# A change to a kernel

A Trainium2 kernel in Tile. Each change is traced through the code before it is run; then its result is given, and at the end why.

## The inputs

From the reference program:

~~~python
D_MODEL = 2048
BATCH = 1
SEQ = 256
DEPTH = 1
HY_WIDTH = D_MODEL // 2
ATT_WIDTH = D_MODEL - HY_WIDTH
HY_ORDER = 2
HY_SHORT = 3
HY_EMB = 33
HY_BANDS = (HY_EMB - 1) // 2
HY_FFN = 64
HY_DIRS = 2
HY_TARGET = 1e-2
HY_FAST_DECAY = 0.3
HY_SLOW_DECAY = 1.5
HEAD_DIM = 128
N_HEADS = ATT_WIDTH // HEAD_DIM
N_KV_HEADS = 2
Q_PER_KV = N_HEADS // N_KV_HEADS
KV_WIDTH = N_KV_HEADS * HEAD_DIM
ROPE_THETA = 10000.0
ROPE_AXIS_DIM = HEAD_DIM // 2
GRID_W = 64
Q_BLOCK = 128
IN_WIDTH = (HY_ORDER + 1) * HY_WIDTH + ATT_WIDTH + 2 * KV_WIDTH
N_EXPERTS = 16
EXPERT_FF = 1536
CAPACITY_FACTOR = 2
NORM_EPS = 1e-6
DN_ALPHA = (2 * DEPTH) ** 0.25
DN_BETA = (8 * DEPTH) ** -0.25
kernel_name = "hymba_hyena_gqa_axial_ec_moe_deepnorm"
~~~

The reference program's inputs, by name, type and shape:

~~~text
x: float32 [1, 256, 2048]
w_in: float32 [2048, 4608]
b_in: float32 [4608]
hy_conv_w: float32 [3, 3072]
hy_conv_b: float32 [3072]
hy_ffn_w1: float32 [33, 64]
hy_ffn_b1: float32 [64]
hy_sin_f1: float32 [64]
hy_ffn_w2: float32 [64, 64]
hy_ffn_b2: float32 [64]
hy_sin_f2: float32 [64]
hy_ffn_w3: float32 [64, 4096]
hy_decay: float32 [2, 2, 1024]
hy_skip: float32 [2, 1024]
q_norm: float32 [128]
k_norm: float32 [128]
g_hy: float32 [1024]
g_attn: float32 [1024]
w_out: float32 [2048, 2048]
ln1_g: float32 [2048]
ln1_b: float32 [2048]
w_router: float32 [2048, 16]
b_router: float32 [16]
w_gate: float32 [16, 2048, 1536]
w_up: float32 [16, 2048, 1536]
w_down: float32 [16, 1536, 2048]
ln2_g: float32 [2048]
ln2_b: float32 [2048]
~~~

## The kernel

This version passes the check below. Parts that the changes do not touch are left out, as marked.

~~~python
import itertools
import math
from contextlib import ExitStack
import numpy as np
import concourse.bass as bass
import concourse.tile as tile
from concourse import mybir
F32 = mybir.dt.float32
FR = mybir.dt.float32r
AF = mybir.ActivationFunctionType
ALU = mybir.AluOpType
AX = mybir.AxisListType
D = 2048
L = 256
KD = D // 128
HW = 1024
NCT = HW // 128
NH = 8
E = 16
FF = 1536
CAP = 32
EPS = 1e-6
ALPHA = 2.0 ** 0.25
SLOT = 3072
OUT_CHUNKS = [(0, 384), (384, 384), (768, 384), (1152, 384), (1536, 256), (1792, 256)]
# ... lines 26 to 37 stand in the diff
    i = np.arange(128)
    tau = i + 0.5
    k = np.stack([i, 255 - i])
    th = 2.0 * math.pi * (k + 0.5) / 512.0
    ang = tau[:, None, None] * th[None]
# ... lines 43 to 48 left out
    f4 = np.float32
    inv = f4(1.0) / (f4(10000.0) ** (np.arange(0, 64, 2, dtype=f4) / f4(64)))
    tok = np.arange(L)
    rang = np.concatenate([(tok // 64).astype(f4)[:, None] * inv, (tok % 64).astype(f4)[:, None] * inv], 1)
    rc, rs = np.cos(rang), np.sin(rang)
    rc2 = np.concatenate([rc, rc], 1).reshape(2, 128, 128).transpose(1, 0, 2)
    rs2 = np.concatenate([-rs, rs], 1).reshape(2, 128, 128).transpose(1, 0, 2)
    t = np.linspace(0.0, 1.0, L, dtype=f4)
    nt = -t[l]
    mix = [cf, sf, fc, fs, ic, si, nt, rc2, rs2]
    mix = np.concatenate([m.reshape(128, -1).astype(f4) for m in mix], 1)
    w = f4(2.0 * math.pi) * np.arange(L, dtype=f4)[:, None] / f4(L)
    f = np.linspace(1e-4, 15, 16, dtype=f4)[None]
    emb = np.concatenate([t[:, None], np.cos(f * w), -np.sin(f * w)], 1).astype(f4)
    embt = emb[l.T.reshape(-1)].T
    sel = np.zeros((128, 16), f4)
# ... lines 65 to 71 stand in the diff
    n = {k: np.asarray(v) for k, v in i.items()}
    x = n["x"].reshape(L, D)
    o = {}
    o["mixc"], embt, o["base"] = constants()
    o["xt"] = c(x.T.reshape(KD, 128, L).transpose(1, 0, 2))
    o["xr"] = c(x.reshape(2, 128, D).transpose(1, 0, 2))
    dei = np.concatenate([np.arange(0, 128, 2), np.arange(1, 128, 2)])
    cols = []
    qo, ko, vo = 3 * HW, 3 * HW + 1024, 3 * HW + 1280
    cols += [ko + dei, ko + 128 + dei, vo + np.arange(128), vo + 128 + np.arange(128)]
    cols += [qo + h * 128 + dei for h in range(NH)]
    qkv = np.concatenate(cols)
    hy = np.concatenate([j * HW + ct * 128 + np.arange(128) for ct in range(NCT) for j in range(3)])
    perm = np.concatenate([hy, qkv])
    w = n["w_in"][:, perm].reshape(2, 8, 128, 12, 384)
    o["win"] = c(w.transpose(3, 0, 2, 1, 4).reshape(12, 2, 128, SLOT))
    o["bqkv"] = c(n["b_in"][qkv].reshape(1, 1536))
    hp = np.zeros((128, NCT, 18), np.float32)
    for j in range(3):
        s = slice(j * HW, (j + 1) * HW)
        hp[:, :, 5 * j] = n["b_in"][s].reshape(NCT, 128).T
        for m in range(3):
            hp[:, :, 5 * j + 1 + m] = n["hy_conv_w"][m, s].reshape(NCT, 128).T
        hp[:, :, 5 * j + 4] = n["hy_conv_b"][s].reshape(NCT, 128).T
    for m in range(2):
# ... lines 97 to 104 stand in the diff
    nrm = []
    for g in (n["q_norm"], n["k_norm"]):
        nrm += [g[0::2], g[1::2], g[1::2], g[0::2]]
    o["nrm"] = c(np.concatenate(nrm).reshape(1, 512))
    ffn = np.concatenate([n["hy_ffn_w2"], n["hy_ffn_b1"][:, None], n["hy_sin_f1"][:, None],
                          n["hy_ffn_b2"][:, None], n["hy_sin_f2"][:, None]], 1)
    o["ffn"] = c(np.concatenate([ffn, ffn], 0))
    o["emb"] = c(np.concatenate([embt, n["hy_ffn_w1"]], 1))
    w3 = n["hy_ffn_w3"].reshape(64, 4, NCT, 128).transpose(2, 0, 1, 3).reshape(NCT, 64, 512)
    o["w3"] = c(np.concatenate([w3, w3], 1))
    o["dec"] = c(n["hy_decay"].reshape(4, NCT, 128).transpose(1, 0, 2).reshape(NCT, 1, 512))
    wo = n["w_out"].reshape(2, 8, 128, D)
    o["wo"] = c(np.concatenate([wo[:, :, :, a:a + b].transpose(0, 2, 1, 3).reshape(2, 128, 8 * b)
# ... lines 118 to 120 left out
    o["w_down"] = c(n["w_down"].reshape(E, 12, 128, 8, 256).transpose(0, 3, 2, 1, 4).reshape(E, 8, 128, SLOT))
    o["rows"] = c(np.stack([n["ln1_g"], n["ln1_b"], n["ln2_g"], n["ln2_b"]]).reshape(1, 4 * D))
    return o
ORDER = ["mixc", "base", "xt", "xr", "win", "bqkv", "par", "nrm", "ffn", "emb", "w3", "dec", "wo",
         "w_gate", "w_up", "w_down", "rows"]
def body(tc, a, out, upto=None):
    nc = tc.nc
    V, S, G, T, Q = nc.vector, nc.scalar, nc.gpsimd, nc.tensor, nc.sync
    main = ExitStack()
    def bcast(ap, n, off=0):
        return bass.AP(tensor=ap.tensor, offset=ap.offset + off, ap=[[0, 128], [1, n]])
    per = main.enter_context(tc.tile_pool(name="per", bufs=1, side="left"))
    ring_a = main.enter_context(tc.tile_pool(name="ra", bufs=RA, side="left"))
# ... lines 134 to 141 stand in the diff
    def slot(dt=F32):
        p = rings[state["n"] % len(rings)]
        state["n"] += 1
        return p.tile([128, SLOT], dt, name="w", tag="w")
    def bank(shape, tag="m"):
# ... lines 147 to 165 stand in the diff
    G.memset(nb, 1.0)
    def rsqrt(o, v, shape):
        G.tensor_tensor(o, v, mh[:, 0:1].to_broadcast(shape) if len(shape) == 2 else
                        mh[:, None, 0:1].to_broadcast(shape), op=ALU.pow)
    warm = wk.tile([128, 512], F32, name="warm", tag="dc", bufs=1)
    G.memset(warm, 0.0)
    pw = bank([128, 512])
# ... lines 173 to 179 stand in the diff
    xh = big(FR).rearrange("p (k t) -> p k t", t=L)
    xl = big(FR).rearrange("p (k t) -> p k t", t=L)
    wt = {}
    def load_win(i):
        wt[i] = []
        for h in range(2):
            t = slot()
            Q.dma_start(t, a["win"][i, h])
            wt[i].append(t)
    def xload(k, n, tag, bufs):
        s = wk.tile([128, 256 * n], F32, name="xs", tag=tag, bufs=bufs)
        Q.dma_start(s, a["xt"][:, k:k + n, :].rearrange("p k t -> p (k t)"))
# ... lines 192 to 207 left out
    Q.dma_start(emb, a["emb"])
    Q.dma_start(ffn, a["ffn"])
# ... lines 210 to 212 left out
    w0.append(slot())
    wpart(1, 0, 2)
    xload(12, 4, "pm", 1)
    wpart(1, 2, 2)
    wt[0] = w0
    Q.dma_start(par, a["par"])
# ... lines 219 to 235 stand in the diff
            V.scalar_tensor_tensor(t, r, -cst, t, op0=ALU.mult, op1=ALU.add)
        V.tensor_scalar(t, t, 3.1415925, -3.1415925, op0=ALU.min, op1=ALU.max)
        S.activation(dst, t, AF.Sin)
    def filter_mlp():
        p1 = bank([128, 128])
# ... lines 241 to 255 stand in the diff
    def rope_tables():
        rcs = wk.tile([128, 2, 2, 128], F32, name="rcs", tag="t2", bufs=1)
        Q.dma_start(rcs.rearrange("p z a b -> p (z a b)"), a["mixc"][:, 1538:2050])
        nrm = wk.tile([128, 512], F32, name="nrm", tag="w3", bufs=2)
        Q.dma_start(nrm, bcast(a["nrm"], 512))
        for m in range(2):
# ... lines 262 to 271 stand in the diff
    rsq = pa.tile([128, 2, NH], F32, name="rsq")
    nrsq = pa.tile([128, 2, NH], F32, name="nrsq")
    qts = {}
    def units(srcs, n, per_unit, mm):
        todo = [(t, u) for t in srcs for u in range(per_unit)]
# ... lines 277 to 287 left out
    def qkv_proj(i, box):
        ts = wt.pop(NCT + i)
        ps = [bank([128, 512], f"ip{t}") for t in range(2)]
        box.extend(ps)
        def mm(kp, h, l):
            for kk in range(2):
                k = 2 * kp + kk
                c = slice(kk * 384, (kk + 1) * 384)
                for t in range(2):
                    ts_ = slice(t * 128, (t + 1) * 128)
                    o = ps[t][:, :384]
                    T.matmul(o, xh[:, k, ts_], h[:, c], start=k == 0, stop=False)
                    T.matmul(o, xl[:, k, ts_], h[:, c], start=False, stop=False)
# ... lines 301 to 309 stand in the diff
                V.tensor_tensor(vt[:, t, i, :], ps[t][:, vs], bq[:, vs], op=ALU.add)
# ... lines 311 to 322 stand in the diff
        heads = [0, 1] if i == 0 else [0, 1] if i == 1 else [2, 3, 4] if i == 2 else [5, 6, 7]
        if m == 0:
            hs = slice(heads[0], heads[0] + n)
            V.tensor_scalar(rsq[:, :, hs], r[:, :, :n], 128.0 ** -0.5, None, op0=ALU.mult)
# ... lines 327 to 334 stand in the diff
            for z in range(2):
                V.tensor_tensor(tb[:, :n, z * 64:(z + 1) * 64], raw[:, t, :n, (1 - z) * 64:(2 - z) * 64],
                                tabs[:, m, 1, t, None, z * 64:(z + 1) * 64].to_broadcast([128, n, 64]),
                                op=ALU.mult)
            V.tensor_tensor(ta[:, :n], ta[:, :n], tb[:, :n], op=ALU.add)
# ... lines 340 to 346 stand in the diff
            for t in range(2):
                T.transpose(pt[:, t * 128:(t + 1) * 128], rot[t][:, j, :], ident)
# ... lines 349 to 355 stand in the diff
        yield
        live = []
        while gens or live:
            if gens:
                live.append(gens.pop(0))
            for g in list(live):
                if next(g, None) is None:
                    live.remove(g)
            yield
    def attend(h):
        kv = h // 4
        qT = qts.pop(h)
# ... lines 368 to 377 stand in the diff
        V.reciprocal(st[:, :, 3], st[:, :, 2])
        for t in range(2):
            V.tensor_scalar(p[:, t, :], p[:, t, :], st[:, t, 3:4], None, op0=ALU.mult)
        yield True
        pt = bank([128, 2, L])
# ... lines 383 to 406 stand in the diff
        w3 = wk.tile([128, 512], F32, name="w3", bufs=2)
        Q.dma_start(w3, a["w3"][ct])
# ... lines 409 to 419 stand in the diff
            V.tensor_tensor(hw, hw, ph[z], op=ALU.mult)
            if z == 0:
                G.memset(hw[0:1, 256:512], 0.0)
# ... lines 423 to 429 stand in the diff
                T.matmul(pe[:, p_, :], tb_[:, p_, :], pm[:, z, p_, :], start=True, stop=True)
            ev = wk.tile([128, 2, 128], F32, name="ev", bufs=1)
            S.activation(ev.rearrange("p a b -> p (a b)"), pe[:, 0, :], AF.Copy)
            od = pe[:, 1, :].rearrange("p (a b) -> p a b", a=2)
            V.tensor_tensor(gt[:, :, z, 0, :], od, ev, op=ALU.add)
            if z == 0:
                V.tensor_tensor(gt[:, :, z, 1, :], ev, od, op=ALU.subtract)
            else:
                V.tensor_tensor(gt[:, :, z, 1, :], od, ev, op=ALU.subtract)
        done.add(ct)
    def conv(u, cti, o, dcol, y):
        cs = wk.tile([128, 2, 128], F32, name="cs", bufs=2)
        V.tensor_tensor(cs[:, 0, :], u[:, 128:256], u[:, 127::-1], op=ALU.add)
        V.tensor_tensor(cs[:, 1, :], u[:, 128:256], u[:, 127::-1], op=ALU.subtract)
        yield
        pt = bank([128, 2, 128])
        for z in range(2):
            T.transpose(pt[:, z, :], cs[:, z, :], ident)
        ct = wk.tile([128, 2, 128], F32, name="cst", bufs=2)
# ... lines 449 to 487 left out
    def hy_mix(ct, os_):
        us = []
        for j in range(3):
            pd = wk.tile([128, L + 2], F32, name="pd", bufs=2)
            G.memset(pd[:, 0:L + 2:L + 1], 0.0)
            cc = lambda m: hp[:, ct, 5 * j + m:5 * j + m + 1]
            S.activation(pd[:, 1:L + 1], os_[j], AF.Identity, bias=cc(0))
            u = wk.tile([128, L], F32, name=f"u{j}", bufs=2)
            S.activation(u, pd[:, 1:L + 1], AF.Identity, bias=cc(4), scale=cc(2))
            V.scalar_tensor_tensor(u, pd[:, 0:L], cc(1), u, op0=ALU.mult, op1=ALU.add)
            V.scalar_tensor_tensor(u, pd[:, 2:L + 2], cc(3), u, op0=ALU.mult, op1=ALU.add)
            us.append(u)
        y = wk.tile([128, L], F32, name="y", bufs=1)
        yield from conv(us[0], ct, 0, hp[:, ct, 15:16], y)
        V.tensor_tensor(us[1], us[1], y, op=ALU.mult)
        y = wk.tile([128, L], F32, name="y", bufs=1)
# ... lines 504 to 511 stand in the diff
        else:
            sq = wk.tile([128, L], F32, name="sqy", bufs=1)
            G.tensor_tensor(sq, y, y, op=ALU.mult)
            G.tensor_tensor(sqh, sqh, sq, op=ALU.add)
        if ct == NCT - 1:
            token_rms(sqh, 0)
    def token_rms(sq, z):
        pr = bank([128, 2])
        for t in range(2):
# ... lines 521 to 526 stand in the diff
        for g in list(side):
            if next(g, True):
                side.remove(g)
    def first_filters():
        yield
        yield from filter_mlp()
        yield from filters(0)
    for i in range(NCT + 4):
        if i == 1:
            Q.dma_start(wt[1][1], a["win"][1, 1])
        elif i:
            load_win(i)
        if i == NCT - 1:
            rope_tables()
        if i < NCT:
            side.append(first_filters() if i == 0 else filters(i))
        box = []
        for _ in hy_proj(i, box) if i < NCT else qkv_proj(i - NCT, box):
            tick()
# ... lines 546 to 570 stand in the diff
        pc = bank([128, 2, E])
        T.matmul(pc.rearrange("p z e -> p (z e)"), ones.to_broadcast([128, 128]), gs.rearrange("p z e -> p (z e)"),
                 start=True, stop=True)
        V.tensor_copy(rb[:, 0, :], pc[:, 0, :])
        V.tensor_tensor(rb[:, 1, :], pc[:, 1, :], br, op=ALU.add)
    bs = per.tile([128, 2, 8, 6], F32, name="bs")
    pls = []
    def out_proj(half, c0, cn, ps):
        t_ = slot()
# ... lines 580 to 601 stand in the diff
                V.tensor_copy(rt, pt)
            yield
# ... lines 604 to 616 stand in the diff
        for t in range(2):
            T.matmul(pls[1][:, t, :], lt[:, t * 128:(t + 1) * 128], sel, start=t == 0, stop=False,
                     skip_group_check=True)
    for half in (0, 1):
        for ci, (c0, cn) in enumerate(OUT_CHUNKS):
            if half == 1 and ci == 0:
                while side:
# ... lines 624 to 635 stand in the diff
            if half == 1:
                while side:
                    tick()
                side.append(route_chunk(c0, cn) if ci < len(OUT_CHUNKS) - 2 else itertools.chain(
                    route_chunk(c0, cn), route_fold() if ci < len(OUT_CHUNKS) - 1 else ()))
                for q in range(c0 // 256, (c0 + cn) // 256):
                    for t in range(2):
                        V.bn_stats(bs[:, t, q, :], res[:, t, q * 256:(q + 1) * 256])
    while side:
        tick()
# ... lines 646 to 671 stand in the diff
    S.activation(aff, aff, AF.Exp)
    V.tensor_reduce(sm[:, :, 1], aff, axis=AX.X, op=ALU.add)
    V.reciprocal(sm[:, :, 2], sm[:, :, 1])
    V.tensor_tensor(aff, aff, sm[:, :, 2:3].to_broadcast([128, 2, E]), op=ALU.mult)
    for q in range(4):
        for t in range(2):
# ... lines 678 to 694 stand in the diff
    src = pf
    for i in range(4):
        V.max(m8[:, 8 * i:8 * i + 8], src)
        if i < 3:
            V.match_replace(at, m8[:, 8 * i:8 * i + 8], src, -1.0)
            src = at
    V.tensor_scalar(gtm, pf, m8[:, 31:32], None, op0=ALU.is_gt, op1=ALU.add, accum_out=nq)
    V.tensor_scalar(eqm, pf, m8[:, 31:32], None, op0=ALU.is_equal)
    V.tensor_tensor_scan(cg, gtm, gtm, 0.0, op0=ALU.add, op1=ALU.bypass)
# ... lines 704 to 710 stand in the diff
        T.matmul(psl[:, t, :], cg[:, ts_], ident[:E, :E], start=True, stop=False)
        T.matmul(psl[:, t, :], ce[:, ts_], ident[:E, :E], start=False, stop=True)
# ... lines 713 to 719 stand in the diff
    onehot(0, psl)
    V.tensor_copy(slt, psl)
    xgs = {}
    gb = None
    n_exp = E if upto is None else int(upto)
    def gather(g, k):
# ... lines 726 to 732 stand in the diff
            T.matmul(pt, xn[:, t, k * 128:(k + 1) * 128],
                     ohs[g][:, t].rearrange("p e c -> p (e c)"), start=t == 0, stop=t == 1)
        if k % 2:
# ... lines 736 to 751 stand in the diff
    accs = []
# ... lines 753 to 759 stand in the diff
            for t in range(2):
                V.tensor_tensor(acc[:, t, cs], xn[:, t, cs], p, op=ALU.mult)
# ... lines 762 to 779 stand in the diff
                    T.matmul(p[32 * j:32 * j + 32, :384], xg[:, k, c0:c0 + CAP],
# ... lines 781 to 796 stand in the diff
        g4 = pm_.tile([128, 2, 4, CAP], F32, name="g4", bufs=1)
        pt = bank([128, L])
        for t in range(2):
            V.tensor_scalar(g4[:, t], ohs[e // EG][:, t, e % EG, None, :].to_broadcast([128, 4, CAP]), aff[:, t, e:e + 1], None,
                            op0=ALU.mult)
            T.transpose(pt[:, t * 128:(t + 1) * 128], g4[:, t].rearrange("p q c -> p (q c)"), ident)
        sc = pm_.tile([128, L], F32, name="sc", bufs=2)
        S.activation(sc, pt, AF.Copy)
        if e == 0:
            init_acc()
# ... lines 807 to 813 stand in the diff
        for n in range(8):
            w = slot()
            pieces = [(0, 128), (128, 256)] if last and n == 7 else [(0, 256)]
            for a0, a1 in pieces:
                c3 = lambda v: v.rearrange("p (b c) -> p b c", c=256)[:, :, a0:a1]
                if len(pieces) > 1:
                    Q.dma_start(c3(w), c3(a["w_down"][e, n]))
                else:
                    Q.dma_start(w, a["w_down"][e, n])
                py = bank([128, L])[:, :a1 - a0]
                for c in range(3):
                    for j in range(4):
                        T.matmul(py[32 * j:32 * j + 32, :], hT[:, c, 32 * j:32 * j + 32], c3(w)[:, 3 * j + c, :],
# ... lines 827 to 829 left out
                po = bank([128, 2, L])[:, :, :a1 - a0]
# ... lines 831 to 834 left out
                if last:
                    for t in range(2):
                        V.bn_stats(bs2[:, t, n + (a0 > 0), :], acc[:, t, ds_])
                    if a1 < 256 or n < 7:
                        V.tensor_tensor(acc[:, :, ds_], acc[:, :, ds_], gb[:, None, ds_].to_broadcast([128, 2, a1 - a0]),
                                        op=ALU.mult)
            if e % EG == EG - 1 and e + 1 < E:
                for k in (2 * n, 2 * n + 1):
                    gather(e // EG + 1, k)
    for e in range(n_exp):
        if e == n_exp - 1:
            room = big().rearrange("p (z d) -> p z d", d=D)
# ... lines 847 to 878 stand in the diff
    for t in range(2):
# ... lines 880 to 886 stand in the diff
def _close(*st):
    for s in st:
        s.close()
def kernel(**inputs):
# ... lines 891 to 904 left out
~~~

## The check

Each version is built for the chip and then run in the instruction-level simulator with its race detector on. The run must end, and the outputs must be finite and agree with the reference within bounds. A version can fail by a data race, a semaphore race, a deadlock, NaN or inf, wrong values, a read of memory that it has not written, or a refusal by the build. The simulator fills memory that was never written with NaN and refuses most reads of bytes that still belong to an earlier tile. Tile gives a tile its slot at its first write; tiles of one tag take their slots in the order in which the code first writes them, while other ready work may be reordered; a deadlock over slots is found when the kernel is built.

## Change 1, to the kernel above

~~~diff
--- before.py
+++ after.py
@@ -26,12 +26,24 @@
 EG = 2
 MAGIC = 12582912.0
 KL = OUT_CHUNKS[-1][0] // 128
-RA, RB, RC_ = 3, 6, 3
+RA = 3
+RB = 4
+RD = 4
+RC_ = 2
 NSPLIT = 4
 AHEAD = 2
+XCI = 3
+XH = 0
+PRE = (0, 1, 2)
+AHD = (0,)
 FSTEP = 3
+F0 = 0
+F1 = 1
+F2 = 1
 EXTRA = 4
-HOT1, HOT2, HOT3 = 4, 6, 4
+Y2 = 2
+HOT1 = 4
+HOT2 = 14
 WARM = 3
 PI2 = [6.28125, 0.0019350051879882812, 3.0199159819e-07]
 def constants():
@@ -65,7 +77,7 @@
     for g in range(4):
         sel[32 * g + np.arange(16), np.arange(16)] = 1.0
     base = np.concatenate([np.eye(128, dtype=f4), sel, np.tile(np.arange(1, 33, dtype=f4), (128, 1)),
-                           np.ones((128, 1), f4)], 1)
+                           np.ones((128, 1), f4), np.full((128, 1), ALPHA, f4)], 1)
     return np.ascontiguousarray(mix), np.ascontiguousarray(embt), np.ascontiguousarray(base)
 def layout(i):
     c = np.ascontiguousarray
@@ -97,8 +109,7 @@
         hp[:, :, 15 + m] = n["hy_skip"][m].reshape(NCT, 128).T
     hp[:, :, 17] = n["g_hy"].reshape(NCT, 128).T
     ln = lambda v: v.reshape(KD, 128).T
-    wr = np.zeros((128, KD, 32), np.float32)
-    wr[:, :, :E] = n["w_router"].reshape(KD, 128, E).transpose(1, 0, 2)
+    wr = n["w_router"].reshape(KD, 128, E).transpose(1, 0, 2)
     o["par"] = c(np.concatenate([ln(n["ln1_g"]), ln(n["ln1_b"]), wr.reshape(128, -1),
                                  np.broadcast_to(n["b_router"], (128, E)), n["g_attn"].reshape(NH, 128).T,
                                  hp.reshape(128, -1)], 1))
@@ -134,8 +145,9 @@
     s1b = ExitStack()
     pb = s1b.enter_context(tc.tile_pool(name="pb", bufs=1, side="left"))
     s1a = ExitStack()
-    pa = s1a.enter_context(tc.tile_pool(name="pa", bufs=1, side="right"))
-    wk = s1a.enter_context(tc.tile_pool(name="wk", bufs=2, side="right"))
+    pa = s1a.enter_context(tc.tile_pool(name="pa", bufs=1, side="left"))
+    s1h = ExitStack()
+    wk = s1h.enter_context(tc.tile_pool(name="wk", bufs=2, side="right"))
     psum = main.enter_context(tc.tile_pool(name="psum", bufs=2, space=bass.MemoryType.PSUM))
     rings = [ring_a]
     state = {"n": 0}
@@ -147,19 +159,18 @@
         return psum.tile(shape, F32, name=tag, tag=tag, bufs=4 if tag == "m" else 2)
     def big(dt=F32):
         return per.tile([128, 4096], dt, name="big", tag="big", bufs=2)
-    def dump(t, cols):
-        Q.dma_start(out.rearrange("b s d -> (b s) d")[:t.shape[0], :cols], t)
-    base = per.tile([128, 177], F32, name="base")
-    par = per.tile([128, 712], F32, name="par")
+    base = per.tile([128, 178], F32, name="base")
+    par = per.tile([128, 456], F32, name="par")
     ident = base[:, 0:128]
     sel = base[:, 128:144]
     iota = base[:, 144:176]
     ones = base[:, 176:177]
+    alpha = base[:, 177:178]
     g1, b1 = par[:, 0:16], par[:, 16:32]
-    wr = par[:, 32:544].rearrange("p (k e) -> p k e", e=32)
-    br = par[:, 544:560]
-    g_att = par[:, 560:568]
-    hp = par[:, 568:712].rearrange("p (c n) -> p c n", n=18)
+    wr = par[:, 32:288].rearrange("p (k e) -> p k e", e=E)
+    br = par[:, 288:304]
+    g_att = par[:, 304:312]
+    hp = par[:, 312:456].rearrange("p (c n) -> p c n", n=18)
     mh = per.tile([128, 8], F32, name="mh")
     V.memset(mh, -0.5)
     nb = per.tile([128, 2, 2], F32, name="nb")
@@ -173,7 +184,7 @@
     for _ in range(WARM):
         T.matmul(pw, warm[:, :128], warm, start=True, stop=True)
     emb = wk.tile([33, 320], F32, name="emb", tag="w3", bufs=2)
-    ffn = pa.tile([128, 68], F32, name="ffn")
+    ffn = wk.tile([128, 68], F32, name="ffn", bufs=1)
     pre = wk.tile([128, 8], F32, name="pre", tag="y", bufs=1)
     V.memset(pre, 0.0)
     S.activation(pre, pre, AF.Sin)
@@ -219,17 +230,18 @@
     w1 = [slot(), slot()]
     Q.dma_start(w1[0], a["win"][1, 0])
     Q.dma_start(base, a["base"])
-    mixc = pa.tile([128, 1538], F32, name="mixc")
+    mixc = wk.tile([128, 1538], F32, name="mixc", bufs=1)
     Q.dma_start(mixc, a["mixc"][:, 0:1538])
     wt[1] = w1
     tab = lambda n: mixc[:, n * 256:(n + 1) * 256].rearrange("p (a b) -> p a b", a=2)
     CF, SF, FC, FS, IC, IS = [tab(n) for n in range(6)]
     NT = mixc[:, 1536:1538]
-    h2 = pa.tile([128, 128], F32, name="h2")
-    def sine(dst, ps, b, f):
-        t = wk.tile([128, 128], F32, name="sa", tag="hw", bufs=2)
-        r = wk.tile([128, 128], F32, name="sb", tag="hw", bufs=2)
-        V.tensor_scalar(t, ps, b, f, op0=ALU.add, op1=ALU.mult)
+    h2 = wk.tile([128, 2, 128], FR, name="h2", bufs=1)
+    def sine(dst, ps, b, f, n):
+        t = wk.tile([128, n], F32, name="sa", tag="hw", bufs=2)
+        r = wk.tile([128, n], F32, name="sb", tag="hw", bufs=2)
+        for i, p in enumerate(ps):
+            V.tensor_scalar(t[:, i * 128:(i + 1) * 128], p, b, f, op0=ALU.add, op1=ALU.mult)
         V.tensor_scalar(r, t, 1.0 / (2.0 * math.pi), MAGIC, op0=ALU.mult, op1=ALU.add)
         V.tensor_scalar(r, r, -MAGIC, None, op0=ALU.add)
         for cst in PI2:
@@ -241,15 +253,20 @@
         for z in range(2):
             T.matmul(p1[64 * z:64 * z + 64, :], emb[:, 256:320], emb[:, 128 * z:128 * z + 128], start=True, stop=True)
         h1 = wk.tile([128, 128], F32, name="h1", tag="dc", bufs=1)
-        sine(h1, p1, ffn[:, 64:65], ffn[:, 65:66])
-        yield
-        yield
-        yield
-        p2 = bank([128, 128])
+        sine(h1, [p1], ffn[:, 64:65], ffn[:, 65:66], 128)
+        yield
+        yield
+        yield
+        p2 = [bank([128, 128]) for _ in range(2)]
         for z in range(2):
             zs = slice(64 * z, 64 * z + 64)
-            T.matmul(p2[zs, :], ffn[zs, 0:64], h1[zs, :], start=True, stop=True)
-        sine(h2, p2, ffn[:, 66:67], ffn[:, 67:68])
+            for q in range(2):
+                T.matmul(p2[z][64 * q:64 * q + 64, :], ffn[zs, 0:64], h1[zs, :], start=True, stop=True)
+        hf = wk.tile([128, 256], F32, name="hf", tag="sqy", bufs=1)
+        sine(hf, p2, ffn[:, 66:67], ffn[:, 67:68], 256)
+        hr = h2.rearrange("p z l -> p (z l)")
+        S.activation(hr, hf, AF.Copy)
+        V.tensor_tensor(hr[64:128], hf[64:128], hr[64:128].bitcast(F32), op=ALU.subtract)
         yield
         yield
     tabs = pa.tile([128, 2, 2, 2, 128], F32, name="tabs")
@@ -262,10 +279,10 @@
             for z, tb_ in enumerate((rcs[:, 0], rcs[:, 1])):
                 gsl = nrm[:, (2 * m + z) * 128:(2 * m + z + 1) * 128]
                 G.tensor_tensor(tabs[:, m, z], tb_, gsl[:, None, :].to_broadcast([128, 2, 128]), op=ALU.mult)
-    mxh = pb.tile([128, KD, L], FR, name="mxh")
-    mxl = pb.tile([128, KD, L], FR, name="mxl")
-    sqa = pb.tile([128, L], F32, name="sqa")
-    sqh = pb.tile([128, L], F32, name="sqh")
+    mxh = [p.tile([128, KD // 2, L], FR, name="mxh") for p in (pa, pb)]
+    mxl = [p.tile([128, KD // 2, L], FR, name="mxl") for p in (pa, pb)]
+    sqa = pa.tile([128, L], F32, name="sqa")
+    sqh = pa.tile([128, L], F32, name="sqh")
     rr = per.tile([128, 2, 2], F32, name="rr")
     kT = pa.tile([128, 2, L], F32, name="kT")
     vt = pa.tile([128, 2, 2, 128], F32, name="vt")
@@ -301,9 +318,9 @@
                     T.matmul(o, xh[:, k, ts_], l[:, c], start=False, stop=k == KD - 1)
         yield from units(ts, 768, 4, mm)
     def qkv_post(i, ps):
-        bq = wk.tile([128, 384], F32, name="bq", bufs=1)
+        bq = pa.tile([128, 384], F32, name="bq", bufs=1)
         Q.dma_start(bq, bcast(a["bqkv"], 384, i * 384))
-        raw = wk.tile([128, 2, 3, 128], F32, name="raw", bufs=1)
+        raw = pa.tile([128, 2, 3, 128], F32, name="raw", bufs=1)
         for t in range(2):
             if i < 2:
                 vs = slice(256, 384) if i == 0 else slice(0, 128)
@@ -311,12 +328,12 @@
             qs = slice(0, 256) if i == 0 else slice(128, 384) if i == 1 else slice(0, 384)
             n = (qs.stop - qs.start) // 128
             V.tensor_tensor(raw[:, t, :n].rearrange("p h d -> p (h d)"), ps[t][:, qs], bq[:, qs], op=ALU.add)
-        ss = wk.tile([128, 2, 3], F32, name="ss", bufs=2)
+        ss = pa.tile([128, 2, 3], F32, name="ss", bufs=2)
         for t in range(2):
             for j in range(n):
-                jk = wk.tile([128, 128], F32, name="jk", tag="sqy", bufs=1)
+                jk = pa.tile([128, 128], F32, name="jk", bufs=1)
                 S.activation(jk, raw[:, t, j], AF.Square, accum_out=ss[:, t, j:j + 1])
-        r = wk.tile([128, 2, 3], F32, name="r", bufs=2)
+        r = pa.tile([128, 2, 3], F32, name="r", bufs=2)
         V.tensor_scalar(ss[:, :, :n], ss[:, :, :n], 1.0 / 128.0, EPS, op0=ALU.mult, op1=ALU.add)
         rsqrt(r[:, :, :n], ss[:, :, :n], [128, 2, n])
         m = 1 if i == 0 else 0
@@ -327,8 +344,8 @@
             V.tensor_scalar(nrsq[:, :, hs], r[:, :, :n], -(128.0 ** -0.5), None, op0=ALU.mult)
         rot = [None, None]
         for t in range(2):
-            ta = wk.tile([128, 3, 128], F32, name="ta", bufs=2)
-            tb = wk.tile([128, 3, 128], F32, name="tb", bufs=1)
+            ta = pa.tile([128, 3, 128], F32, name="ta", bufs=2)
+            tb = pa.tile([128, 3, 128], F32, name="tb", bufs=1)
             rot[t] = ta
             G.tensor_tensor(ta[:, :n], raw[:, t, :n], tabs[:, m, 0, t, None, :].to_broadcast([128, n, 128]),
                             op=ALU.mult)
@@ -340,7 +357,8 @@
             if m == 1:
                 for j in range(2):
                     V.tensor_scalar(ta[:, j], ta[:, j], r[:, t, j:j + 1], None, op0=ALU.mult)
-        yield
+        for _ in range(Y2):
+            yield
         gens = []
         for j in range(n):
             pt = bank([128, L])
@@ -349,7 +367,7 @@
             if m == 1:
                 dst = kT[:, j, :]
             else:
-                dst = wk.tile([128, L], F32, name="qT", bufs=3)
+                dst = pa.tile([128, L], F32, name="qT", bufs=3)
                 qts[heads[j]] = dst
                 gens.append(attend(heads[j]))
             S.activation(dst, pt, AF.Copy)
@@ -368,10 +386,10 @@
         ps = bank([128, 2, L])
         for t in range(2):
             T.matmul(ps[:, t, :], qT[:, t * 128:(t + 1) * 128], kT[:, kv, :], start=True, stop=True)
-        st = wk.tile([128, 2, 4], F32, name="st", bufs=2)
+        st = pa.tile([128, 2, 4], F32, name="st", bufs=2)
         V.tensor_reduce(st[:, :, 0], ps, axis=AX.X, op=ALU.max)
         V.tensor_tensor(st[:, :, 1], st[:, :, 0], nrsq[:, :, h], op=ALU.mult)
-        p = wk.tile([128, 2, L], F32, name="p", bufs=2)
+        p = pa.tile([128, 2, L], F32, name="p", bufs=2)
         for t in range(2):
             S.activation(p[:, t, :], ps[:, t, :], AF.Exp, bias=st[:, t, 1:2], scale=rsq[:, t, h:h + 1],
                          accum_out=st[:, t, 2:3])
@@ -383,24 +401,23 @@
         for kb in range(2):
             for t in range(2):
                 T.transpose(pt[:, kb, t * 128:(t + 1) * 128], p[:, t, kb * 128:(kb + 1) * 128], ident)
-        pT = wk.tile([128, 2, L], F32, name="pT", bufs=1)
+        pT = pa.tile([128, 2, L], F32, name="pT", bufs=1)
         S.activation(pT, pt, AF.Copy)
         yield True
         po = bank([128, L])
         for kb in range(2):
             T.matmul(po, vt[:, kb, kv, :], pT[:, kb, :], start=kb == 0, stop=kb == 1)
-        S.activation(mxh[:, 8 + h, :], po, AF.Copy, scale=g_att[:, h:h + 1])
-        V.scalar_tensor_tensor(mxl[:, 8 + h, :], po, g_att[:, h:h + 1], mxh[:, 8 + h, :].bitcast(F32),
+        S.activation(mxh[1][:, h, :], po, AF.Copy, scale=g_att[:, h:h + 1])
+        V.scalar_tensor_tensor(mxl[1][:, h, :], po, g_att[:, h:h + 1], mxh[1][:, h, :].bitcast(F32),
                                op0=ALU.mult, op1=ALU.subtract)
         if h == 0:
             S.activation(sqa, po, AF.Square)
         else:
-            sq = wk.tile([128, L], F32, name="sq", bufs=1)
+            sq = pa.tile([128, L], F32, name="sq", bufs=1)
             S.activation(sq, po, AF.Square)
             G.tensor_tensor(sqa, sqa, sq, op=ALU.add)
     def filters(ct):
-        if ct:
-            yield
+        for _ in range(F0 if ct else 0):
             yield
         gt = wk.tile([128, 2, 2, 2, 128], F32, name="gt", bufs=2)
         gts[ct] = gt
@@ -409,11 +426,19 @@
         dc = wk.tile([128, 512], F32, name="dc", bufs=1)
         Q.dma_start(dc, bcast(a["dec"], 512, ct * 512))
         S.activation(dc, dc, AF.Abs)
+        wh = wk.tile([128, 512], FR, name="wh", tag="hw", bufs=2)
+        wl = wk.tile([128, 512], FR, name="wl", tag="hw", bufs=2)
+        for _ in range(F1 if ct else 0):
+            yield
+        S.activation(wh, w3, AF.Copy)
+        G.tensor_tensor(wl, w3, wh.bitcast(F32), op=ALU.subtract)
+        for _ in range(F2 if ct else 1):
+            yield
         pm = wk.tile([128, 2, 2, L], F32, name="pm", bufs=1)
         ph = [bank([128, 512]) for _ in range(2)]
         for z in range(2):
-            zs = slice(64 * z, 64 * z + 64)
-            T.matmul(ph[z], h2[zs, :], w3[zs, :], start=True, stop=True)
+            T.matmul(ph[z], h2[:, z, :], wh, start=True, stop=False)
+            T.matmul(ph[z], h2[:, z, :], wl, start=False, stop=True)
         for z in range(2):
             hw = wk.tile([128, 512], F32, name="hw", bufs=2)
             S.activation(hw, dc, AF.Exp, scale=NT[:, z:z + 1])
@@ -423,7 +448,7 @@
             G.tensor_tensor(pm[:, 0, z], hw[:, 0:256], hw[:, 256:512], op=ALU.add)
             G.tensor_tensor(pm[:, 1, z], hw[:, 0:256], hw[:, 256:512], op=ALU.subtract)
         for z, tb_ in enumerate((FC, FS)):
-            for _ in range(FSTEP if z == 0 else 1):
+            for _ in range(FSTEP if z == 0 and ct else 1):
                 yield
             pe = bank([128, 2, L])
             for p_ in range(2):
@@ -504,8 +529,8 @@
         yield from conv(us[1], ct, 1, hp[:, ct, 16:17], y)
         V.tensor_tensor(us[2], us[2], y, op=ALU.mult)
         y = us[2]
-        S.activation(mxh[:, ct, :], y, AF.Copy, scale=hp[:, ct, 17:18])
-        V.scalar_tensor_tensor(mxl[:, ct, :], y, hp[:, ct, 17:18], mxh[:, ct, :].bitcast(F32),
+        S.activation(mxh[0][:, ct, :], y, AF.Copy, scale=hp[:, ct, 17:18])
+        V.scalar_tensor_tensor(mxl[0][:, ct, :], y, hp[:, ct, 17:18], mxh[0][:, ct, :].bitcast(F32),
                                op0=ALU.mult, op1=ALU.subtract)
         if ct == 0:
             G.tensor_tensor(sqh, y, y, op=ALU.mult)
@@ -521,6 +546,11 @@
             T.matmul(pr[:, t:t + 1], sq[:, t * 128:(t + 1) * 128], ones, start=True, stop=True)
         V.tensor_scalar(rr[:, z], pr, 1.0 / HW, EPS, op0=ALU.mult, op1=ALU.add)
         rsqrt(rr[:, z], rr[:, z], [128, 2])
+    pre = {}
+    def ahead(pool):
+        i = len(pre)
+        w = pre["w_gate", i] = pool.tile([128, SLOT], F32, name="w", tag="w")
+        Q.dma_start(w, a["w_gate"][0, i])
     gts, done = {}, set()
     side = []
     def tick():
@@ -546,25 +576,21 @@
         while len(side) > (1 if i == 0 else 0) and i < NCT + 3:
             tick()
         side.append(hy_mix(i, box) if i < NCT else qkv_post(i - NCT, box))
-    if upto == "mix":
-        while side:
-            tick()
-        token_rms(sqa, 1)
-        s1a.close()
-        for z in range(2):
-            Q.dma_start(out.rearrange("b s d -> (b s) d")[128 * z:128 * z + 128, :],
-                        mxh.rearrange("p a b -> p (a b)")[:, z * 2048:(z + 1) * 2048].bitcast(F32))
-        return _close(s1b, main)
+        if i == NCT:
+            s1h.close()
+            ring_b = main.enter_context(tc.tile_pool(name="rb", bufs=RB, side="right"))
+        elif i > NCT and i - NCT - 1 in PRE:
+            ahead(ring_b)
     res = big().rearrange("p (t d) -> p t d", t=2)
     Q.dma_start(res, a["xr"])
     for t in range(2):
         S.activation(res[:, t, :], res[:, t, :], AF.Copy, scale=ALPHA)
-    gb_ = pb.tile([128, KD, E], F32, name="gb_", tag="rt", bufs=2)
-    V.tensor_tensor(gb_, wr[:, :, :E], b1[:, :, None].to_broadcast([128, KD, E]), op=ALU.mult)
+    gb_ = pa.tile([128, KD, E], F32, name="gb_", tag="raw", bufs=1)
+    V.tensor_tensor(gb_, wr, b1[:, :, None].to_broadcast([128, KD, E]), op=ALU.mult)
     gw = wr
-    V.tensor_tensor(gw, wr, g1[:, :, None].to_broadcast([128, KD, 32]), op=ALU.mult)
+    V.tensor_tensor(gw, wr, g1[:, :, None].to_broadcast([128, KD, E]), op=ALU.mult)
     gs = pb.tile([128, 2, E], F32, name="gs")
-    V.tensor_reduce(gs[:, 0, :], gw[:, :, :E].rearrange("p k e -> p e k"), axis=AX.X, op=ALU.add)
+    V.tensor_reduce(gs[:, 0, :], gw.rearrange("p k e -> p e k"), axis=AX.X, op=ALU.add)
     V.tensor_reduce(gs[:, 1, :], gb_.rearrange("p k e -> p e k"), axis=AX.X, op=ALU.add)
     rb = per.tile([128, 2, E], F32, name="rb")
     def router_consts():
@@ -580,22 +606,22 @@
         Q.dma_start(t_[:, :8 * cn], a["wo"][half, :, 8 * c0:8 * (c0 + cn)])
         def mm(kp, h, l):
             for kk in range(2):
-                k = 8 * half + 2 * kp + kk
+                k = 2 * kp + kk
                 c = slice(kk * cn, (kk + 1) * cn)
                 first, last = kp + kk == 0, kp == 3 and kk == 1
                 for t in range(2):
                     ts_ = slice(t * 128, (t + 1) * 128)
                     o = ps[t][:, :cn]
-                    T.matmul(o, mxh[:, k, ts_], h[:, c], start=first, stop=False)
-                    T.matmul(o, mxl[:, k, ts_], h[:, c], start=False, stop=False)
-                    T.matmul(o, mxh[:, k, ts_], l[:, c], start=False, stop=last)
+                    T.matmul(o, mxh[half][:, k, ts_], h[:, c], start=first, stop=False)
+                    T.matmul(o, mxl[half][:, k, ts_], h[:, c], start=False, stop=False)
+                    T.matmul(o, mxh[half][:, k, ts_], l[:, c], start=False, stop=last)
         yield from units([t_], 2 * cn, 4, mm)
     def route_chunk(c0, cn):
         for k in range(c0 // 128, (c0 + cn) // 128):
             pt = bank([128, L])
             for t in range(2):
                 T.transpose(pt[:, t * 128:(t + 1) * 128], res[:, t, k * 128:(k + 1) * 128], ident)
-            rt = pb.tile([128, L], F32, name="rt", bufs=2)
+            rt = spare[:, k % 3]
             if k % 2 or k >= KL:
                 S.activation(rt, pt, AF.Copy)
             else:
@@ -604,13 +630,13 @@
             if k == 0:
                 pls.append(bank([128, L]))
             if k < KL:
-                T.matmul(pls[0][32 * (k % 4):32 * (k % 4) + 32, :], gw[:, k, :], rt, start=k < 4, stop=k >= KL - 4)
+                T.matmul(pls[0][32 * (k % 4):32 * (k % 4) + 32, :], par[:, 32 + E * k:64 + E * k], rt, start=k < 4, stop=k >= KL - 4)
                 continue
             for t in range(2):
-                T.matmul(pls[1][:, t, :], rt[:, t * 128:(t + 1) * 128], gw[:, k, :E], start=False, stop=k == KD - 1,
+                T.matmul(pls[1][:, t, :], rt[:, t * 128:(t + 1) * 128], gw[:, k, :], start=False, stop=k == KD - 1,
                          skip_group_check=True)
     def route_fold():
-        lt = pb.tile([128, L], F32, name="lt", tag="rt", bufs=2)
+        lt = spare[:, 3]
         S.activation(lt, pls[0], AF.Copy)
         yield
         pls.append(bank([128, 2, E]))
@@ -624,12 +650,19 @@
                     tick()
                 token_rms(sqa, 1)
                 s1a.close()
-                ring_b = main.enter_context(tc.tile_pool(name="rb", bufs=RB, side="right"))
+                ring_d = main.enter_context(tc.tile_pool(name="rd", bufs=RD, side="right"))
             ps = [bank([128, 512], f"ip{t}") for t in range(2)]
             for _ in out_proj(half, c0, cn, ps):
                 tick()
             if half == 0 and ci == 1:
                 router_consts()
+            if half == 0 and ci in AHD:
+                ahead(ring_b)
+            if half == XH and ci == XCI:
+                room = big()
+                spare = room[:, SLOT:].rearrange("p (n t) -> p n t", t=L)
+                extra = pre["w_up", EXTRA] = room[:, :SLOT]
+                Q.dma_start(extra, a["w_up"][0, EXTRA])
             for t in range(2):
                 rs_ = res[:, t, c0:c0 + cn]
                 V.scalar_tensor_tensor(rs_, ps[t][:, :cn], rr[:, half, t:t + 1], rs_, op0=ALU.mult, op1=ALU.add)
@@ -646,26 +679,28 @@
     s1b.close()
     pm_ = main.enter_context(tc.tile_pool(name="pm", bufs=1, side="left"))
     ring_c = main.enter_context(tc.tile_pool(name="rc", bufs=RC_, side="left"))
-    rings[:] = [ring_b] * RB + [ring_c] * RC_ + [ring_a] * RA
-    state["n"] = 0
-    extra = big()[:, :SLOT]
-    Q.dma_start(extra, a["w_up"][0, EXTRA])
-    def moments(bs):
-        mv = per.tile([128, 5, 2], F32, name="mv", bufs=2)
+    rings[:] = [ring_b] * RB + [ring_d] * RD + [ring_a] * RA + [ring_c] * RC_
+    state["n"] = len(pre) - 1
+    def moments(bs, pre=None):
+        mv = per.tile([128, 6, 2], F32, name="mv", bufs=2)
         for t in range(2):
             V.bn_aggr(mv[:, 0:2, t], bs[:, t])
         V.tensor_scalar(mv[:, 2], mv[:, 1], EPS, None, op0=ALU.add)
         G.tensor_tensor(mv[:, 3], mv[:, 2], mh[:, 0:2], op=ALU.pow)
+        if pre:
+            pre(mv)
         V.scalar_tensor_tensor(mv[:, 4], mv[:, 0], -1.0, mv[:, 3], op0=ALU.mult, op1=ALU.mult)
         return mv
     pg = pls[1]
     xn = res
     aff = per.tile([128, 2, E], F32, name="aff")
-    mv = moments(bs)
+    def center(mv):
+        V.tensor_scalar(mv[:, 5], mv[:, 0], -1.0, None, op0=ALU.mult)
+        for t in range(2):
+            V.scalar_tensor_tensor(aff[:, t], rb[:, 0], mv[:, 5, t:t + 1], pg[:, t], op0=ALU.mult, op1=ALU.add)
+    mv = moments(bs, center)
     for t in range(2):
-        V.scalar_tensor_tensor(aff[:, t], rb[:, 0], mv[:, 4, t:t + 1], rb[:, 1], op0=ALU.mult, op1=ALU.add)
-    for t in range(2):
-        V.scalar_tensor_tensor(aff[:, t], pg[:, t], mv[:, 3, t:t + 1], aff[:, t], op0=ALU.mult, op1=ALU.add)
+        V.scalar_tensor_tensor(aff[:, t], aff[:, t], mv[:, 3, t:t + 1], rb[:, 1], op0=ALU.mult, op1=ALU.add)
     sm = per.tile([128, 2, 3], F32, name="sm")
     V.tensor_reduce(sm[:, :, 0], aff, axis=AX.X, op=ALU.max)
     V.tensor_tensor(aff, aff, sm[:, :, 0:1].to_broadcast([128, 2, E]), op=ALU.subtract)
@@ -678,17 +713,17 @@
             cs = slice(q * 512, (q + 1) * 512)
             S.activation(xn[:, t, cs], res[:, t, cs], AF.Identity, bias=mv[:, 4, t:t + 1], scale=mv[:, 3, t:t + 1])
     hot = bank([128, 512], "ip0")
-    def warm_up(n):
+    def warm_up(n, src):
         for _ in range(n):
-            T.matmul(hot, ident, par[:, :512], start=True, stop=True)
-    warm_up(HOT1)
+            T.matmul(hot[:, :256], ident, src, start=True, stop=True)
+    warm_up(HOT1, spare[:, (KD - 1) % 3])
     pf = bank([E, L])
     for t in range(2):
         T.transpose(pf[:, t * 128:(t + 1) * 128], aff[:, t, :], ident)
-    at = pm_.tile([E, L], F32, name="at", tag="h", bufs=2)
-    gtm = pm_.tile([E, L], F32, name="gtm", tag="h", bufs=2)
-    eqm = pm_.tile([E, L], F32, name="eqm", tag="hT", bufs=2)
-    cg = pm_.tile([E, L], F32, name="cg", tag="hT", bufs=2)
+    at = pm_.tile([E, L], F32, name="at", tag="h")
+    gtm = pm_.tile([E, L], F32, name="gtm", tag="g4")
+    eqm = pm_.tile([E, L], F32, name="eqm", tag="hT")
+    cg = pm_.tile([E, L], F32, name="cg", tag="xg")
     ce = pm_.tile([E, L], F32, name="ce", tag="sc", bufs=2)
     m8 = pm_.tile([E, 32], F32, name="m8")
     nq = pm_.tile([E, 1], F32, name="nq")
@@ -704,7 +739,7 @@
     V.tensor_tensor_scan(ce, eqm, eqm, nq[:, 0:1], op0=ALU.add, op1=ALU.bypass)
     G.tensor_tensor(cg, cg, gtm, op=ALU.mult)
     V.tensor_tensor(ce, ce, eqm, op=ALU.mult)
-    warm_up(HOT2)
+    warm_up(HOT2, par[:, :256])
     psl = bank([128, 2, E])
     for t in range(2):
         ts_ = slice(t * 128, (t + 1) * 128)
@@ -713,7 +748,7 @@
     slt = pm_.tile([128, 2, E], F32, name="slt")
     ohs = {}
     def onehot(g, src):
-        oh = ohs[g] = pm_.tile([128, 2, EG, CAP], F32, name="oh", bufs=3)
+        oh = ohs[g] = pm_.tile([128, 2, EG, CAP], F32, name="oh", bufs=2)
         for t in range(2):
             V.tensor_tensor(oh[:, t], iota[:, None, :].to_broadcast([128, EG, CAP]),
                             src[:, t, EG * g:EG * (g + 1), None].to_broadcast([128, EG, CAP]), op=ALU.is_equal)
@@ -726,7 +761,7 @@
         if k == 0:
             if g:
                 onehot(g, slt)
-            xgs[g] = pm_.tile([128, KD, EG * CAP], F32, name="xg", tag="xg", bufs=2)
+            xgs[g] = pm_.tile([128, KD, EG * CAP], F32, name="xg", tag="xg")
         xg = xgs[g]
         pt = bank([128, EG * CAP])
         for t in range(2):
@@ -736,16 +771,14 @@
             S.activation(xg[:, k, :], pt, AF.Identity, bias=b1[:, k:k + 1], scale=g1[:, k:k + 1])
         else:
             V.tensor_scalar(xg[:, k, :], pt, g1[:, k:k + 1], b1[:, k:k + 1], op0=ALU.mult, op1=ALU.add)
-    def row_tiles(r0, fill):
-        rows = pm_.tile([128, D // 2], F32, name="rows", tag="xg", bufs=2)
-        lead = pm_.tile([128, 128], F32, name="lead", bufs=1)
-        V.memset(lead, fill)
+    def row_tiles(r0):
+        rows = slot()
         for z in range(4):
-            G.dma_start(rows[32 * z:32 * z + 1, :], a["rows"][:, r0 * D + z * 1024:r0 * D + (z + 1) * 1024])
+            G.dma_start(rows[32 * z:32 * z + 1, :1024], a["rows"][:, r0 * D + z * 1024:r0 * D + (z + 1) * 1024])
         def chunk(z, q, tag="m"):
             p = bank([128, 512], tag)
             p0 = 64 * z + 32 * (q // 2)
-            T.matmul(p, lead[p0:p0 + 1, :], rows[p0:p0 + 1, q % 2 * 512:q % 2 * 512 + 512], start=True, stop=True,
+            T.matmul(p, alpha[p0:p0 + 1, :].to_broadcast([1, 128]), rows[p0:p0 + 1, q % 2 * 512:q % 2 * 512 + 512], start=True, stop=True,
                      tile_position=(p0, 0))
             return p
         return chunk
@@ -753,7 +786,7 @@
     def init_acc():
         acc = big().rearrange("p (t d) -> p t d", t=2)
         accs.append(acc)
-        chunk = row_tiles(0, ALPHA)
+        chunk = row_tiles(0)
         for q in range(4):
             cs = slice(q * 512, (q + 1) * 512)
             p = chunk(0, q)
@@ -762,18 +795,17 @@
             p = chunk(1, q)
             for t in range(2):
                 V.tensor_tensor(acc[:, t, cs], acc[:, t, cs], p, op=ALU.add)
-    def proj(e, nm, tag, pre=None):
+    def proj(e, nm, tag, step=None):
         xg = xgs[e // EG]
         c0 = (e % EG) * CAP
         p = bank([128, 512], tag)
         for s in range(8):
-            if e == 0 and nm == "w_up" and s == EXTRA:
-                w = extra
-            else:
+            w = pre.pop((nm, s), None)
+            if w is None:
                 w = slot()
                 Q.dma_start(w, a[nm][e, s])
-            if pre:
-                pre(s)
+            if step:
+                step(s)
             for kk in range(2):
                 k = 2 * s + kk
                 for j in range(4):
@@ -781,16 +813,16 @@
                              w[:, kk * FF + j * 384:kk * FF + (j + 1) * 384], start=k == 0, stop=k == KD - 1)
         return p[:, :384]
     def expert(e):
-        pre = None
+        step = None
         if e == 0:
             for k in range(2):
                 gather(0, k)
-            def pre(s):
+            def step(s):
                 for k in (2 * s + 2, 2 * s + 3):
                     if k < KD:
                         gather(0, k)
-        pg_ = proj(e, "w_gate", "ip0", pre)
-        h = pm_.tile([128, 384], F32, name="h", bufs=2)
+        pg_ = proj(e, "w_gate", "ip0", step)
+        h = pm_.tile([128, 384], F32, name="h")
         S.activation(h, pg_, AF.Silu)
         pu_ = proj(e, "w_up", "ip1")
         V.tensor_tensor(h, h, pu_, op=ALU.mult)
@@ -807,7 +839,7 @@
         pt = bank([128, 3, 128])
         for c in range(3):
             T.transpose(pt[:, c, :], h[:, c * 128:(c + 1) * 128], ident)
-        hT = pm_.tile([128, 3, 128], F32, name="hT", bufs=2)
+        hT = pm_.tile([128, 3, 128], F32, name="hT")
         S.activation(hT, pt, AF.Copy)
         acc = accs[0]
         last = e == n_exp - 1
@@ -847,32 +879,29 @@
             st, gb = room[:, 0], room[:, 1]
             rw = slot(FR)[:, :D]
             G.memset(st, 0.0)
-            for z in range(3):
-                Q.dma_start(st[32 * z:32 * z + 2, :], a["rows"].rearrange("o (r d) -> (o r) d", d=D)[2:4, :])
+            for p0, r0, rn in ((0, 2, 2), (2, 2, 1), (32, 2, 2)):
+                Q.dma_start(st[p0:p0 + rn, :], a["rows"].rearrange("o (r d) -> (o r) d", d=D)[r0:r0 + rn, :])
             S.activation(rw, st, AF.Copy)
             V.tensor_tensor(rw[32:34], st[32:34], rw[32:34].bitcast(F32), op=ALU.subtract)
-            pick = pm_.tile([2, 128], F32, name="pick")
-            V.tensor_copy(pick, ident[0:2, 0:1].to_broadcast([2, 128]))
             for q in range(4):
                 p = bank([128, 512])
-                T.matmul(p, pick, st[0:2, q * 512:(q + 1) * 512], start=True, stop=True)
+                T.matmul(p, ident[0:2, 0:1].to_broadcast([2, 128]), st[0:2, q * 512:(q + 1) * 512], start=True, stop=True)
                 S.activation(gb[:, q * 512:(q + 1) * 512], p, AF.Copy)
-            nb = pm_.tile([128, 2, 66], F32, name="nb")
+            nb = pm_.tile([128, 2, 34], F32, name="nb", tag="oh", bufs=2)
             V.memset(nb, 0.0)
             V.memset(nb[:, :, 1:34:32], 1.0)
             bs2 = pm_.tile([128, 2, 9, 6], F32, name="bs2")
         expert(e)
     acc = accs[0]
-    warm_up(HOT3)
     mv = moments(bs2)
     V.tensor_tensor(acc[:, :, D - 128:], acc[:, :, D - 128:], gb[:, None, D - 128:].to_broadcast([128, 2, 128]),
                     op=ALU.mult)
     nh = pm_.tile([128, 2], FR, name="nh")
     V.tensor_copy(nh, mv[:, 4])
     V.tensor_copy(nb[:, :, 0:33:32], nh.bitcast(F32)[:, :, None].to_broadcast([128, 2, 2]))
-    V.tensor_tensor(nb[:, :, 64], mv[:, 4], nh.bitcast(F32), op=ALU.subtract)
-    lead = pm_.tile([66, 2, 128], FR, name="lead2")
-    pt = bank([66, 2, 128], "ip1")
+    V.tensor_tensor(nb[:, :, 2], mv[:, 4], nh.bitcast(F32), op=ALU.subtract)
+    lead = pm_.tile([34, 2, 128], FR, name="lead2", tag="h")
+    pt = bank([34, 2, 128], "ip1")
     for t in range(2):
         T.transpose(pt[:, t, :], nb[:, t, :], ident)
     V.tensor_copy(lead, pt)
@@ -880,7 +909,7 @@
         for q in range(4):
             cs = slice(q * 512, (q + 1) * 512)
             p = bank([128, 512])
-            T.matmul(p, lead[:, t, :], rw[0:66, cs], start=True, stop=True)
+            T.matmul(p, lead[:, t, :], rw[0:34, cs], start=True, stop=True)
             V.scalar_tensor_tensor(acc[:, t, cs], acc[:, t, cs], mv[:, 3, t:t + 1], p, op0=ALU.mult, op1=ALU.add)
             Q.dma_start(out.rearrange("b (t p) d -> p (b t) d", p=128)[:, t, cs], acc[:, t, cs])
     main.close()
~~~

### Trace

1. Hunks in order.
- Constants: RA 3, RB 4, RD 4, RC_ 2, PRE (0,1,2), AHD (0,), XCI 3, XH 0; HOT3 gone.
- `base` gains an ALPHA column (178); `wr` unpadded, `par` 456 wide.
- `pa` moves left; `wk` gets its own stack `s1h` (right); `ffn`, `mixc`, `h2` move to `wk`.
- `h2` becomes FR [128,2,128]; `p2` two banks; `hf` on tag "sqy".
- `mxh`, `mxl` split over `pa`/`pb`; `sqa`, `sqh` and qkv/attention temporaries move to `pa`.
- `filters`: `wh`, `wl` on tag "hw", two matmuls per `ph[z]`, new yields.
- `ahead`, dict `pre`; `s1h.close()` at i == 8, `ring_b` opened there.
- `gb_` on tag "raw"; `rt`, `lt` become slices of `spare`; `ring_d`; `room = big()` at half 0, ci 3.
- `rings` order, `state["n"]`; `center` in `moments`; `warm_up(n, src)`.
- Routing tiles retagged; `oh` bufs 2; `xg`, `h`, `hT` single slot.
- `row_tiles` uses `slot()` and `alpha`; last stage uses 34 rows.

2. `par` offsets: 16+16+256+16+8+144 = 456, matching the slices. The router matmul reads `par[:, 32+16k:64+16k]`. KL = 14, so k = 13 reads 240:272, inside `wr`. Output rows 0..15 of each quadrant are gw[k]; rows 16..31 are gw[k+1], finite, and `sel` is zero on them. The fold is unchanged.

3. Filter MLP. `p2[z][64q:64q+64]` holds block z twice. Row tiles z = 0, 1 write different banks, as the Trainium skill's "PSUM — Partial Sum Buffer" page requires. `sine` fills all 256 columns of `t`. `hr` rows 0..63 hold hi, rows 64..127 hold lo; both inputs of the subtraction start at partition 64. `w3` is duplicated over both halves, so `ph[z]` = (hi+lo)·wh + (hi+lo)·wl. The ffn columns 66, 67 are duplicated too. The product is preserved.

4. Tag "hw", two slots. First writes for ct 0: sa, sb, sa, sb, then wh, wl (the filters follow `filter_mlp` in one generator), then hw0, hw1. hw0 needs the slot of `wh`, freed after the `ph` matmuls, which read only `h2`, `wh`, `wl`. No cycle there. The `ph` banks need tag "m" slots; generators interleave through `tick`, and the other holders in `conv` are left out (449 to 487), so nothing is concluded about them. `hf` on "sqy" is released after two reads, before `sqy` of ct 1.

5. GpSimd writes `wl` as float32r. Is that legal? The Trainium skill does not say for compute on that engine. Operands are SBUF only. The hi/lo split in `units` is left out (277 to 287). This stays an open build risk, not a shown fault.

6. Closing `wk` at i == 8. Is anything still traced against it later? At i = 7 the drain empties `side` (filters(7)), then `hy_mix(7)` is appended. At i = 8 `while len(side) > 0` drains it, then `qkv_post(0)` is appended, then `s1h.close()`. `qkv_post` and `attend` now allocate their SBUF tiles only from `pa`; `tabs` is in `pa`; `rope_tables` ran at i = 7. `token_rms(sqh, 0)` ran inside `hy_mix(7)`. Where `units` takes its split tiles is left out.

7. Name `pre`: the `wk` tile is used for the Sin warm-up before `pre = {}` rebinds it. `moments(bs, pre=None)` shadows it locally; `expert` and `proj` renamed theirs to `step`. `proj` sees the dict.

8. Prefetch. i = 9, 10, 11 give keys w_gate 0, 1, 2; half 0, ci 0 gives 3 (len 3). Four tiles fill `ring_b` (4 slots). At ci 3 ("w_up", 4) is added, len 5, `state["n"]` = 4. `rings` has 13 entries; index 4 is `ring_d`. Expert 0 pops gate 0..3 and up 4; later experts find nothing and load. Gate 4..7 take `ring_d`; up 0,1,2 `ring_a`; up 3, 5 `ring_c`; up 6, 7 `ring_b`, whose gate tiles were read earlier by `proj`. The order matches.

9. Tag "big", two slots: xh, xl, res, room, acc, last room. `room` is first written at half 0, after both xh and xl had their last reads in `qkv_proj(3)`. `acc` needs the slot of `room`: last reads are `extra` in w_up of expert 0, routing and `warm_up(HOT1)`, all traced before `init_acc()`. The last room takes the slot of `res`, whose last reader is `gather(7, k)` in expert 13. Closed.

10. `spare` is columns 3072:4096, four slices of 256. `rt` uses 0..2, written before its matmul; `lt` uses 3. `warm_up(HOT1, spare[:, 0])` reads the k = 15 transpose, written. `par[:, :256]` is loaded. Tile tracks the reuse of a slice as WAR on the same tile.

11. `out_proj`: k now 0..7 within `mxh[half]`; heads write index h of half 1, Hyena index ct of half 0. `s1a.close()` at half 1 follows the last reads of `mxh[0]`, `sqa`, `gb_`. `gb_` on "raw" (1 KiB under 3 KiB): `qkv_post(3)` is appended but not ticked, so the order is raw(2), `gb_`, raw(3). `gb_` is released by its reduce, which depends on nothing later.

12. `center`: aff = (rb0·(−mean) + pg)·rstd + rb1, equal to the old sum. `mv[:,5]` is written before use; one PSUM input.

13. Single slots in `pm_`. `at`("h"), `gtm`("g4"), `eqm`("hT"), `cg`("xg") are each on distinct tags and finish by the `psl` matmuls. Next `xg` for group g+1 is gathered in the down loop of the odd expert, after its `proj` reads. `oh` with two slots: oh[g+1] needs oh[g−1], already consumed. `nb` on "oh" is written before expert 15 and takes the slot of oh6, last read in expert 13; oh7 stays live. `lead` takes "h" after expert 15. `h` of e+1 follows the transposes of h(e). No cycle.

14. `row_tiles`: `rows[32z, :1024]` written, `chunk` reads the same rows at p0 = 0, 32, 64, 96 within 1024 columns. `alpha[p0]` starts at the same partition. A broadcast stationary operand is used here and in the `gb` matmul; the `ones.to_broadcast` form shows the builder accepts it with fp32, and the values are ALPHA and [1,0].

15. Last stage. `st` is zeroed, rows 0,1 = g,b, row 2 = g, rows 32,33 = g,b; the DMAs are disjoint. `rw` rows: g_hi, b_hi, g_hi, then lo at 32, 33. `nb` columns: 0 = nh, 1 = 1, 2 = residual, 32 = nh, 33 = 1. Sum = nh·g + b + residual·g_hi, as before. `rw` stays live through expert 15; it is one of its ring's slots and that ring has others cycling, since eight w_down and sixteen proj loads release in order.

16. Space, in KiB. Phase one: `per` about 35.5, `ra` 36, `pb` about 16 plus unseen split tiles, `pa` about 46, coexisting with `wk`. After i = 8: 35.5+36+16+46+48 = 182 plus split tiles. Half 1: 35.5+36+16+48+48 = 184 plus split tiles. Expert phase: 13 slots are 156, plus `per` 36, plus `pm_` about 13 (xg 4, h 1.5, hT 1.5, g4 1, sc 2, oh 1, unseen down tile): about 205 against ≈208. In bytes: 159744 + 32768 + 712 + 1824 + about 900 of small tiles + about 11800 = 207750, under about 212,800; the unseen tile at lines 827 to 834 must fit in about 5 KiB. Before the change 12 slots and a larger `pm_` were held, so the total cannot be finished but shows no excess.

17. Weighing. No printed line gives a certain fault. Open risks, in order met: refusal for space or for the float32r GpSimd write, then a slot cycle on tag "m". The riskiest new access is `ring_b` reusing the bytes of `wk`, closed by the drain `while len(side) > ...` before `s1h.close()`. The forecast is a pass.

Verdict before the run: it passes the check (chance of passing: 62 in 100).

### Result

The version passed the check.

## Why change 1 passed

A near version failed with a data race:

~~~text
PsumBankConflict: PSUM bank conflict (core 0): PE WRITE(m_275) and the earlier PE WRITE(m_275) both use PSUM bank 1, partitions 0-31, and nothing orders them: the earlier instruction is PE instruction #96 and engine PE is only synchronized with PE instructions through #41. PSUM collision: two Tensor Engine matmuls from different row tiles (stationary operands at SBUF partitions 0 and 64, tiling mode 64x64) write the same PSUM bank quadrant (partitions 0-63 and 0-63) without ordering. The PE array runs different row tiles of one tiling mode concurrently; on trn2 this is NRT error 1004 (PSUM_COLLISION) at 4 or more fp32 columns per matmul and silently wrong sums at 1-2 columns.
[cut]
~~~

From that version to this one:

~~~diff
--- before.py
+++ after.py
@@ -241,5 +241,6 @@
         t = wk.tile([128, n], F32, name="sa", tag="hw", bufs=2)
         r = wk.tile([128, n], F32, name="sb", tag="hw", bufs=2)
-        V.tensor_scalar(t, ps, b, f, op0=ALU.add, op1=ALU.mult)
+        for i, p in enumerate(ps):
+            V.tensor_scalar(t[:, i * 128:(i + 1) * 128], p, b, f, op0=ALU.add, op1=ALU.mult)
         V.tensor_scalar(r, t, 1.0 / (2.0 * math.pi), MAGIC, op0=ALU.mult, op1=ALU.add)
         V.tensor_scalar(r, r, -MAGIC, None, op0=ALU.add)
@@ -253,15 +254,15 @@
             T.matmul(p1[64 * z:64 * z + 64, :], emb[:, 256:320], emb[:, 128 * z:128 * z + 128], start=True, stop=True)
         h1 = wk.tile([128, 128], F32, name="h1", tag="dc", bufs=1)
-        sine(h1, p1, ffn[:, 64:65], ffn[:, 65:66], 128)
-        yield
-        yield
-        yield
-        p2 = bank([128, 2, 128])
+        sine(h1, [p1], ffn[:, 64:65], ffn[:, 65:66], 128)
+        yield
+        yield
+        yield
+        p2 = [bank([128, 128]) for _ in range(2)]
         for z in range(2):
             zs = slice(64 * z, 64 * z + 64)
             for q in range(2):
-                T.matmul(p2[64 * q:64 * q + 64, z, :], ffn[zs, 0:64], h1[zs, :], start=True, stop=True)
+                T.matmul(p2[z][64 * q:64 * q + 64, :], ffn[zs, 0:64], h1[zs, :], start=True, stop=True)
         hf = wk.tile([128, 256], F32, name="hf", tag="sqy", bufs=1)
-        sine(hf, p2.rearrange("p z l -> p (z l)"), ffn[:, 66:67], ffn[:, 67:68], 256)
+        sine(hf, p2, ffn[:, 66:67], ffn[:, 67:68], 256)
         hr = h2.rearrange("p z l -> p (z l)")
         S.activation(hr, hf, AF.Copy)
~~~

The weak place is the second layer of `filter_mlp`. Before the change each row tile z wrote its own half, `p2[zs, :]`, so the stationary operands at SBUF partitions 0 and 64 shared one bank but never a quadrant. The change duplicates each block over both halves: for each z, q = 0 writes partitions 0-63 and q = 1 writes 64-127.

The near version kept one tile, `p2 = bank([128, 2, 128])`, which is 256 fp32 columns in one bank. There `p2[64 * q:64 * q + 64, z, :]` at q = 0 put `ffn[0:64]` and `ffn[64:128]` on partitions 0-63 of that bank. This matches the message: operands at partitions 0 and 64, tiling mode 64x64, partitions 0-63 twice. The message names only `m_275`, so the tile is likely `p2`.

The rule is in the message and in the Trainium skill, "PSUM — Partial Sum Buffer": different row tiles may not write one bank at the same time, and disjoint columns do not help. The page is the stricter, speaking of the bank, with the error measured per bank and quadrant.

The passing line is `p2 = [bank([128, 128]) for _ in range(2)]`. Each z has its own live tile and bank, the two q are column tiles of one row tile, and `sine` reads the banks one by one. Behaviour on the chip: not run.

The trace in hindsight. Step 3 decided it: "Row tiles z = 0, 1 write different banks". Step 17 ranked the reuse of `wk` as the riskiest access instead.

Step 15 is loose at "sixteen proj loads release in order": `rings` has 13 entries and `rw` falls on `ring_a`, so expert 15's 24 loads put only four on `ring_a`, eight each on `ring_b` and `ring_d`, and four on `ring_c`; its conclusion, that the other slots of `ring_a` keep cycling, holds.

The result settles the build doubts: the float32r write of `wl` by GpSimd (step 5), space (step 16) and a slot cycle on tag "m" (step 4). Steps 4, 5, 6 and 16 rested on left-out lines; step 14 inferred builder behaviour from `ones.to_broadcast`.

To carry over. When a change widens the output of matmuls whose operands start at different SBUF partitions (0 and 64 here) so that they cover the same PSUM partitions, check that each row tile has its own PSUM tile; separate columns of one bank do not keep them apart.
